# A change to a kernel

A Trainium2 kernel in raw Bass. Each change is traced through the code before it is run; then its result is given, and at the end why.

## The inputs

From the reference program:

~~~python
D_MODEL = 1024
BATCH = 1
SEQ = 256
DEPTH = 1
CTX_LEN = 256
GRID_W = 64
D_MIX = D_MODEL
RW_WIDTH = D_MIX // 2
RW_HEAD = 64
RW_HEADS = RW_WIDTH // RW_HEAD
DECAY_LORA = 64
AAA_LORA = 64
MLA_WIDTH = D_MIX - RW_WIDTH
MLA_HEADS = 8
QK_NOPE = 64
QK_ROPE = 32
QK_DIM = QK_NOPE + QK_ROPE
V_HEAD = MLA_WIDTH // MLA_HEADS
Q_LORA = 384
KV_LORA = 256
AXIS_DIM = QK_ROPE // 2
ROPE_THETA = 10000.0
Q_BLOCK = 128
NORM_EPS = 1e-6
LNX_EPS = 64e-5
ATTN_SCALE = QK_DIM ** -0.5
N_SHIFT = 3 * RW_WIDTH + 2 * DECAY_LORA + 2 * AAA_LORA
MLA_LAT = Q_LORA + KV_LORA + QK_ROPE
D_IN = N_SHIFT + RW_WIDTH + MLA_LAT + MLA_WIDTH
SPLITS = (N_SHIFT, N_SHIFT + RW_WIDTH, N_SHIFT + RW_WIDTH + MLA_LAT)
DEPTH_2 = 2
CHUNK = 64
SSM_WIDTH = D_MODEL // 4
SSM_GROUP = 16
SSM_GROUPS = SSM_WIDTH // SSM_GROUP
SSM_STATE = 64
GMLP_WIDTH = D_MODEL // 4
GMLP_HEADS = 4
GMLP_HEAD_DIM = GMLP_WIDTH // GMLP_HEADS
GMLP_WINDOW = 128
DIFF_WIDTH = D_MODEL // 2
DIFF_HEADS = 4
CONV_WIDTH = 3
def setup_inputs(seed=0):
    out = dict(first_inputs(seed))
    for name, value in second_inputs(seed + 1).items():
        if name != "x":
            out[name + "_2"] = value
    return out
def setup_inputs(seed=0):
    import zlib
    import numpy as np
    out = dict(_drawn_inputs(seed))
    spreads = {}
    factors = {'rw_w2': 8.0,
     'rw_a0': 7.277,
     'rw_kk': 5.737,
     'rw_ka': 6.059,
     'rw_lnx_g': 4.962,
     'rw_lnx_b': 8.0,
     'mla_q_norm_g': 8.0,
     'mla_kv_norm_g': 8.0,
     'mla_w_uq': 2.908,
     'ssm_a_re_2': 64.0,
     'ssm_a_im_2': 29.216,
     'ssm_log_dt_2': 29.504,
     'ssm_b_re_2': 40.856,
     'ssm_b_im_2': 43.128,
     'ssm_c_re_2': 40.608,
     'ssm_c_im_2': 41.2,
     'ssm_b_glu_2': 43.393,
     'gmlp_v_g_2': 5.746,
     'gmlp_b_s_2': 5.228,
     'q_norm_g_2': 4.509,
     'k_norm_g_2': 4.938,
     'subln_g_2': 4.937,
     'ffn_norm_g_2': 3.231,
     'conv_b_2': 3.173}
    for name, (base, spread) in spreads.items():
        noise = np.random.default_rng([zlib.crc32(name.encode()), seed]).standard_normal(out[name].shape)
        drawn = base * np.exp(spread * noise) if base else spread * noise
        out[name] = jnp.asarray(drawn.astype(out[name].dtype))
    for name, factor in factors.items():
        out[name] = (out[name] * factor).astype(out[name].dtype)
    return out
~~~

## The kernel

This version passes the check below. Parts that the changes do not touch are left out, as marked.

~~~python
from contextlib import ExitStack
from itertools import count as count_from
import math
import numpy as np
import concourse.bass as bass
from concourse import mybir
ALU = mybir.AluOpType
ACT = mybir.ActivationFunctionType
F32 = mybir.dt.float32
AX_X = mybir.AxisListType.X
MUL, ADD, SUB, MAX, POW = ALU.mult, ALU.add, ALU.subtract, ALU.max, ALU.pow
P = 128
D = 1024
SEQ = 256
KD = D // P
RW, HEAD, HEADS = 512, 64, 8
RB = RW // P
# ... lines 18 to 28 left out
FB = D_FF // P
# ... lines 30 to 33 left out
RING_1, RING_2 = 3, 4
# ... lines 35 to 42 left out
for table, rows in ((COLS_1, (("norm_g", 8), ("mu_prev", 14), ("mu_next", 14), ("w0", 8), ("a0", 8), ("kk", 4), ("ka", 4),
# ... lines 44 to 46 left out
    at = 0
# ... lines 48 to 52 left out
at = 0
# ... lines 54 to 96 left out
def weight_tiles(w):
    tiles = []
    def add(name, src, k, cols, at=0):
        s = src.rearrange("(k p) n -> p k n", p=P)
        half = (k + 1) // 2
# ... lines 102 to 111 stand in the diff
    add("ukv", w["mla_w_ukv"][0], 2, 1024)
    add("out_attention", w["w_out"][0, 512:1024, :], 4, 1024)
    add("out_recurrence", w["w_out"][0, 0:512, :], 4, 1024)
    fg = w["final_g"].rearrange("(o n) -> o n", o=1)
    tiles.append(("final_g", [((2048 + 512 * n, 2560 + 512 * n), None, fg[:, 512 * n:512 * n + 512].to_broadcast([P, 512])) for n in range(2)]))
    for l in range(DEPTH):
        for n, (a, b) in enumerate(((0, 256), (768, 1280), (1280, 1792), (256, 768), (1792, 2304))):
            add(("in2", l, n), w["w_in_2"][l, :, a:b], KD, b - a)
# ... lines 120 to 132 left out
PROJ = [[("w", 0, 0, 128, 512), ("a", 0, 128, 128, 512), ("g", 0, 256, 128, 256), ("g", 1, 384, 128, 256)],
# ... lines 134 to 138 left out
        [("gm", b, 128 * b, 128, 256) for b in range(4)]]
MU_BLOCK = {"r": 0, "k": 4, "v": 8, "w": 12, "a": 13}
SHIFTED = [(k, i) for tile in PROJ for k, i, *_ in tile if k in MU_BLOCK]
GATES = [(k, i) for tile in PROJ for k, i, *_ in tile if k in ("g", "gm")]
LATENTS = [(k, i) for tile in PROJ for k, i, *_ in tile if k in ("cq", "ckv", "kr")]
US = {key: n + 1 for n, key in enumerate(SHIFTED)}
ORDER = ((2, 3, 0, 1), (3, 2, 1, 0))
SCORES = [(0, (0, 1, 2, 3))] * 2 + [(1, (0, 1))] * 2 + [(1, (2, 3))] * 2
BLOCK = 32
# ... lines 148 to 154 stand in the diff
    tiles = weight_tiles(w)
    index = {name: n for n, (name, _) in enumerate(tiles)}
    first_2 = index[("in2", 0, 0)]
    slot_of, fills, replaces, owner, count = [], [], [], {}, {}
    for n, (name, _) in enumerate(tiles):
# ... lines 160 to 166 stand in the diff
        replaces.append(owner.get(s))
        owner[s] = n
    with ExitStack() as ctx:
        def sb(name, shape, dt=F32):
            return ctx.enter_context(nc.sbuf_tensor(name, shape, dt))
        con = sb("con", [P, N_CONST])
        ring = sb("ring", [P, RING_1 * SLOT])
        xc = sb("xc", [P, 4, D])
# ... lines 175 to 177 left out
        small = sb("small", [P, 512])
# ... lines 179 to 183 left out
        def take_work(at, *shape):
            n = int(np.prod(shape))
            assert at + n <= NW, (at, n)
            v = work[:, at:at + n]
            if len(shape) > 1:
                names = "abcd"[:len(shape)]
                v = v.rearrange(f"p ({' '.join(names)}) -> p {' '.join(names)}", **{k: m for k, m in zip(names, shape)})
            return v
        def C(name, n=P, rows=P):
            return con[0:rows, CONST[name]:CONST[name] + n]
        def col(name, n=1, i=0):
            a = COLS_1[name] + i
            return prm[:, a:a + n]
        bank = [ctx.enter_context(nc.psum_tensor(f"bank{b}", [P, 512], F32)) for b in range(8)]
        S = {n: ctx.enter_context(nc.semaphore(n)) for n in SEMAPHORES}
        bank_full = [ctx.enter_context(nc.semaphore(f"bank_full{b}")) for b in range(8)]
        bank_free = [ctx.enter_context(nc.semaphore(f"bank_free{b}")) for b in range(8)]
        slot_full = [ctx.enter_context(nc.semaphore(f"slot_full{s}")) for s in range(RING_2 + 2)]
        turns = {"short": 0, "long": 0}
        place = {}
        def turn(key, pool="short"):
            first, n = (0, 6) if pool == "short" else (6, 2)
            b, use = first + turns[pool] % n, turns[pool] // n
            turns[pool] += 1
            assert key not in place, key
            place[key] = (b, use + 1)
            return bank_free[b], use
        def bank_of(key):
            return bank[place[key][0]]
        def filling(key):
            return bank_full[place[key][0]], 1
        def when_full(key):
            return bank_full[place[key][0]], place[key][1]
        def emptying(key):
            return bank_free[place[key][0]], 1
        def when_empty(key):
            return bank_free[place[key][0]], place[key][1]
        vec_steps = count_from(1)
# ... lines 222 to 233 left out
        grw = take_work(9216, RB, SEQ)
        state = take_work(10240, 2, RB, 64)
        A0 = 10752
# ... lines 237 to 242 left out
        mod_rows = take_work(A0, 2 * D)
        kT = take_work(A0, HEADS, 512)
        gm = take_work(A0 + 4096, RB, SEQ)
        B0 = A0 + 5120
        hT = take_work(B0, KD, 512)
        junk = take_work(B0, D)
        xs = take_work(B0 + 4096, 4, D)
        sqk = take_work(B0 + 4096, RB, 512)
        rn = take_work(B0 + 6144, 512)
        ubuf = take_work(B0 + 8192, 2, 2, 258)
# ... lines 253 to 258 stand in the diff
        U0 = A0 + 11776
        vm = take_work(B0, 4, 512)
        qT = take_work(A0 + 7168, HEADS, SEQ)
        o_tok = take_work(A0 + 8192, 2, 512)
# ... lines 263 to 275 left out
        r_ch = take_work(A0 + 6144, 4, RB, P)
# ... lines 277 to 350 left out
        def shift_dest(key):
            kind, i = key
            return {"w": usw, "a": usa}[kind] if kind in "wa" else {"k": kb, "v": vb, "r": rb}[kind][:, i, :]
# ... lines 354 to 364 left out
        released = []
        @block.tensor
        def _(pe):
# ... lines 368 to 377 left out
            def weights_done(key=None, ins=None):
                if ins is not None:
                    ins.then_inc(S["weights_used"], 1)
                    partly[0] += 1
                released.append((bank_full[place[key][0]], place[key][1]) if ins is None else (S["weights_used"], partly[0]))
# ... lines 383 to 416 left out
            def modulation_rows(n):
                wt = weights(("ada", n), KD, 512)
                modulation_half(n, wt, 0)
                modulation_half(n, wt, 1)
            def modulation_columns(key, rows, n, ns):
                pe.wait_ge(*when_empty(("mod_row", n)))
                if n == ns[0]:
                    pe.wait_ge(*turn(key, "long"))
                b = bank_of(key)
                for m in range(4 * (n - ns[0]), 4 * (n - ns[0]) + 4):
# ... lines 427 to 433 stand in the diff
                b = bank_of(("hT", k))
# ... lines 435 to 451 stand in the diff
                    pe.wait_ge(*turn(("qT", j)))
                    b = bank_of(("qT", j))
                    for i in range(2):
# ... lines 455 to 483 left out
            def weigh_values(i):
                h, t = i // 2, i % 2
                pe.wait_ge(*when_empty(("pT", i)))
                if h == 0:
                    pe.wait_ge(*turn(("o", t), "long"))
# ... lines 489 to 512 left out
            def prepare(n):
# ... lines 514 to 520 left out
                def grams(kind, left, right):
                    for g in range(2):
                        pe.wait_ge(*turn((kind, n, g)))
# ... lines 524 to 577 left out
            def join_quarters(p):
# ... lines 579 to 583 left out
                for il in range(2):
                    for m in range(HEADS):
                        col = 32 * (8 * il + m)
# ... lines 587 to 599 left out
                for il in range(2):
                    for m in range(HEADS):
                        col = 32 * (8 * il + m)
# ... lines 603 to 689 left out
            def read_state(n):
# ... lines 691 to 695 left out
                for g in range(2):
# ... lines 697 to 699 left out
                    for j in range(4):
                        h = 2 * j + g
                        ins = mm(b[:, 64 * h:64 * h + 64], r_ch[lo:lo + 64, n - 4, j, :], state[lo:lo + 64, d, j, :],
# ... lines 703 to 705 left out
                    elif i == 3:
                        ins.then_inc(*filling(("y", c)))
            def project(wt, block):
                kind, i, off, rows, toks = block
# ... lines 710 to 717 stand in the diff
                if ks[0] == 0:
                    pe.wait_ge(*turn(("kr", 0)))
                b = bank_of(("kr", 0))
                for k in ks:
                    for t in range(4):
                        ins = mm(b[32 * t:32 * t + 32, 0:P], wt[:, k, 384:416], hT[:, k, P * t:P * t + P], start=(k == 0), stop=(k == KD - 1))
                if ks[-1] == KD - 1:
# ... lines 725 to 743 left out
            def spread_lengths(ks):
                pe.wait_ge(*when_empty("rn_T"))
                for k in ks:
                    pe.wait_ge(*turn(("kk_x", k)))
                    b = bank_of(("kk_x", k))
                    mm(b[:, :], C("expand", 512, 8)[:, P * k:P * k + P], rn[0:8, :], start=True, stop=True).then_inc(*filling(("kk_x", k)))
            def latent_sums(cs):
# ... lines 751 to 754 left out
                for c in cs:
                    sq, blocks, t = (sq_q, 3, c) if c < 2 else (sq_kv, 2, c - 2)
                    for k in range(blocks):
                        ins = mm(b[:, c:c + 1], sq[:, k, P * t:P * t + P], C("ones", 1), start=(k == 0), stop=(k == blocks - 1))
                if cs[-1] == 5:
                    ins.then_inc(*filling("lat_ssq"))
            for n in range(4):
                blocks = PROJ[n]
# ... lines 763 to 772 stand in the diff
                    at = 0
                    for l in range(DEPTH):
                        for j, rows in enumerate((COLS_2A["all"], COLS_2B["all"])):
                            ins = tr(b[:, at:at + rows], prow2[0:rows, 2 * l + j, :], ident[0:rows, 0:rows])
                            at += rows
                    ins.then_inc(*filling("prm2"))
            wt = weights(("in", 4), KD, 512)
            for t, block in enumerate(PROJ[4]):
# ... lines 781 to 1216 left out
        def _(act):
            A = nc.scalar
            for j, name in enumerate(("c", "c_ctx")):
                src = w[name].rearrange("a (k p) -> (a k) p", p=P) if name == "c" else w[name].rearrange("(k p) -> k p", p=P)
                act.dma_start(crow[8 * j:8 * j + 8, :], src).then_inc(S["crow"], 16)
# ... lines 1222 to 1226 left out
            for name, src in rows.items():
                n = src.shape[0] // P
                act.dma_start(prow[COLS_1[name]:COLS_1[name] + n, :], src.rearrange("(k p) -> k p", p=P)).then_inc(S["params_1"], 16)
            act.wait_ge(S["crow"], 32)
            A.activation(cth[0:16, :], crow[0:16, :], ACT.Tanh, scale=0.5).then_inc(S["c_tanh"], 1)
            def take_row(n):
                act.wait_ge(*when_full(("mod_row", n)))
                b = bank_of(("mod_row", n))
                A.activation(mod_rows[:, 512 * n:512 * n + 512], b[:, :], ACT.Copy).then_inc(*emptying(("mod_row", n)))
            act.wait_ge(S["x_in"], 32)
# ... lines 1237 to 1257 stand in the diff
            sq_done = 0
            for n, blocks in enumerate(PROJ[:6]):
                for at, (kind, i, off, rows_, toks) in enumerate(blocks if n < 5 else (blocks[0], blocks[1], blocks[3], blocks[2])):
                    if n == 4:
                        act.wait_ge(*when_full(("vtok", at)))
                        b = bank_of(("vtok", at))
                        A.activation(vtok[:, at, :], b[:, :], ACT.Copy).then_inc(*emptying(("vtok", at)))
                    key = (kind, i)
                    act.wait_ge(*when_full(key))
                    b = bank_of(key)
                    if kind in MU_BLOCK:
                        m = MU_BLOCK[kind] + i
                        if shifted >= 2:
# ... lines 1271 to 1286 stand in the diff
                    else:
                        lat, sq, g = (lat_q, sq_q, "q_g") if kind == "cq" else (lat_kv, sq_kv, "kv_g")
                        A.activation(lat[:, i, 0:toks], b[:, 0:toks], ACT.Copy, scale=col(g, 1, i))
                        A.activation(sq[:, i, 0:toks], b[:, 0:toks], ACT.Square).then_inc(*emptying(key))
                    if kind == "v":
                        act.wait_ge(S["kkf"], i + 1)
                        A.activation(sqk[:, i, :], kk[:, i, :], ACT.Square).then_inc(S["kk_sq"], 1)
            def gate_tanh(i):
                q = len(GATES) - 4 + i
                act.wait_ge(*when_full(GATES[q]))
                act.wait_ge(*when_empty(GATES[q - 2]))
                A.activation(gtmp[:, q % 2, :], bank_of(GATES[q])[:, 0:SEQ], ACT.Tanh, scale=0.5).then_inc(S["g_tanh"], 1)
# ... lines 1299 to 1313 left out
            def growths(n):
                d = n % 2
                act.wait_ge(S["decays"], n + 1)
                A.activation(small[:, 8 * n:8 * n + 8], small[:, 132 + 8 * d:140 + 8 * d], ACT.Exp, scale=-0.5 * DECAY).then_inc(S["ends"], 1)
                A.activation(E0, LL if d == 0 else thws[1], ACT.Exp, scale=0.5 * DECAY if d == 0 else -0.5 * DECAY).then_inc(S["e_made"], 1)
                if n:
                    act.wait_ge(*when_full(("at", n - 1)))
                A.activation(a_ch, thws[0] if d == 0 else LL, ACT.Exp, scale=-0.5 * DECAY if d == 0 else 0.5 * DECAY).then_inc(S["a_made"], 1)
            def read_growths(n):
                d = n % 2
                A.activation(r_ch[:, n - 4], LL if d == 0 else thws[1], ACT.Exp, scale=-0.5 * DECAY if d == 0 else 0.5 * DECAY).then_inc(S["r_grown"], 1)
            def take_blocks(n):
                for g in range(2):
# ... lines 1327 to 1332 left out
                    A.activation(nt_sb[:, 4 * g:4 * g + 4, :].rearrange("p a b -> p (a b)"), b[:, :], ACT.Copy).then_inc(*emptying(key))
            def take_products(n):
# ... lines 1335 to 1337 left out
                A.activation(factor(n)[:, :, 0:64].rearrange("p (g j) c -> p j g c", g=2), b[:, :].rearrange("p (j g c) -> p j g c", j=4, g=2), ACT.Copy).then_inc(*emptying(key))
                if n < 6:
                    for key, dst in (("bt", b_tok(n)), ("kt", k_tok(n))):
                        act.wait_ge(*when_full((key, n)))
                        b = bank_of((key, n))
                        A.activation(dst, b[:, :], ACT.Copy).then_inc(*emptying((key, n)))
            def take_keyed_values(n):
# ... lines 1345 to 1347 left out
                A.activation(factor(n)[:, :, 64:128], b[:, :].rearrange("p (m c) -> p m c", m=8), ACT.Copy).then_inc(*emptying(key))
# ... lines 1349 to 1373 left out
            def take_keys_values(t, j):
                act.wait_ge(*when_full(("kv", t, j)))
                b = bank_of(("kv", t, j))
                src = b[:, :].rearrange("p (h n) -> p h n", h=4)
# ... lines 1378 to 1522 left out
            for l in range(DEPTH):
# ... lines 1524 to 1622 left out
                def score_weights(n):
# ... lines 1624 to 1628 left out
                    for a, h in enumerate(heads):
                        q = 8 * t + 4 * c + h
                        ins = A.activation(probs[t][:, h, c, :], b[:, keys * a:keys * a + keys], ACT.Exp,
                                           bias=small[:, 16 + q:17 + q], scale=1.0, accum_out=small[:, 32 + q:33 + q])
# ... lines 1633 to 1648 left out
                for j in range(2):
                    act.wait_ge(*when_full(("doT", l, j)))
                    b = bank_of(("doT", l, j))
                    A.activation(mixT[:, 4 + 2 * j:6 + 2 * j, :].rearrange("p a b -> p (a b)"), b[:, :], ACT.Copy, scale=small[:, 366:367]).then_inc(*emptying(("doT", l, j)))
# ... lines 1653 to 1657 left out
                def gelu_part(m):
                    act.wait_ge(S["gelu_in"], FB * l + m + 1)
                    A.activation(ge[:, m % 2, 1, :], ge[:, m % 2, 0, :], ACT.Tanh, scale=GELU_C).then_inc(S["gelu_tanh"], 1)
                for m in range(FB):
# ... lines 1662 to 1664 left out
                    for half in range(2):
                        ins = A.activation(cv[:, m % 2, half, :], hp[:, m % 2, half, 2:SEQ + 2], ACT.Identity, scale=k2(l, "conv2", 1, FB * half + m),
                                           bias=k2(l, "conv_b", 1, FB * half + m))
# ... lines 1668 to 1672 left out
        def _(vec):
            V = nc.vector
            TS, TT, STT, TC = V.tensor_scalar, V.tensor_tensor, V.scalar_tensor_tensor, V.tensor_copy
# ... lines 1676 to 1680 left out
            STT(out=crow[0:16, :], in0=cth[0:16, :], scalar=1.0, in1=crow[0:16, :], op0=ADD, op1=MUL).then_inc(S["c_silu"], 1)
            vec.wait_ge(*when_full("ccol"))
            b = bank_of("ccol")
            vec.wait_ge(S["cc_zero"], 1)
            TS(cc[:, :, 0:2], b[:, 0:16].rearrange("p (j k) -> p k j", j=2), 0.5, None, MUL).then_inc(*emptying("ccol"))
            vec.wait_ge(S["x_in"], 32)
            for t in range(2, 4):
                STT(out=xs[:, t, :], in0=xc[:, t, :], scalar=1.0, in1=xc[:, t, :], op0=MUL, op1=MUL, accum_out=small[:, 112 + t:113 + t]).then_inc(S["ssq_ctx"], 1)
            vec.wait_ge(S["ssq_ctx"], 2)
            vec.wait_ge(S["ssq"], 2)
            TS(small[:, 116:120], small[:, 112:116], 1.0 / D, EPS, MUL, ADD).then_inc(S["var_1"], 1)
            def take_row(n, dst):
                vec.wait_ge(*when_full(("mod_row", n)))
                b = bank_of(("mod_row", n))
                TC(dst, b[:, :]).then_inc(*emptying(("mod_row", n)))
            vec.wait_ge(S["rstd_1"], 1)
            for t in range(4):
                TS(xs[:, t, :], xc[:, t, :], small[:, 116 + t:117 + t], None, MUL).then_inc(S["xs"], 1)
            for k in range(1, KD, 2):
                vec.wait_ge(*when_full(("hT", k)))
                b = bank_of(("hT", k))
                TC(hT[:, k, :], b[:, :]).then_inc(*emptying(("hT", k)))
            vec.wait_ge(*when_full("prm"))
            b = bank_of("prm")
            TC(prm[:, 0:COLS_1["all"]], b[:, 0:COLS_1["all"]]).then_inc(*emptying("prm"))
            vec.wait_ge(*when_empty("prm"))
            TT(small[:, 72:86], col("mu_prev", 14), col("mu_next", 14), ADD).then_inc(S["vec_step"], 1)
            vec.wait_ge(S["vec_step"], next(vec_steps))
            TS(small[:, 72:86], small[:, 72:86], -1.0, 1.0, MUL, ADD).then_inc(S["vec_step"], 1)
            vec.wait_ge(S["vec_step"], next(vec_steps))
            TS(small[:, 88:104], col("w0", 16), 0.5, None, MUL).then_inc(S["vec_step"], 1)
            vec.wait_ge(S["vec_step"], next(vec_steps))
# ... lines 1713 to 1737 stand in the diff
                    key = (kind, i)
                    if kind in MU_BLOCK:
                        m, segs = MU_BLOCK[kind] + i, toks // SEQ
                        vec.wait_ge(*when_empty(key))
                        dst = shift_dest(key)[:, 0:toks].rearrange("p (s n) -> p s n", s=segs)
                        u = ubuf[:, shifted % 2, 0:segs, :]
                        STT(out=dst, in0=u[:, :, 0:SEQ], scalar=col("mu_prev", 1, m), in1=dst, op0=MUL, op1=ADD).then_inc(S["vec_step"], 1)
                        vec.wait_ge(S["vec_step"], next(vec_steps))
                        STT(out=dst, in0=u[:, :, 2:SEQ + 2], scalar=col("mu_next", 1, m), in1=dst, op0=MUL, op1=ADD).then_inc(S["us"], 1)
                        shifted += 1
                        if kind == "k":
# ... lines 1749 to 1760 stand in the diff
                if blocks is PROJ[3]:
                    vec.wait_ge(*when_full("kk_len"))
                    b = bank_of("kk_len")
                    TS(small[:, 256:288], b[:, 0:32], 1e-24, None, MAX).then_inc(*emptying("kk_len"))
            take_row(4, gate_rows[:, 0:512])
            vec.wait_ge(*when_full("rn_T"))
            b = bank_of("rn_T")
            TC(rn[0:8, :], b[0:8, :]).then_inc(*emptying("rn_T"))
            for k in range(RB):
                vec.wait_ge(*when_full(("kk_x", k)))
                b = bank_of(("kk_x", k))
                TT(kk[:, k, :], kk[:, k, :], b[:, :], MUL).then_inc(*emptying(("kk_x", k)))
# ... lines 1773 to 1779 stand in the diff
                v = v.rearrange("p h (a f n) -> p h a f n", a=2, f=2)
                cs, sn = (C(name, 32)[:, 16 * t:16 * t + 16].rearrange("p (o a n) -> p o a n", o=1, a=2).to_broadcast([P, n, 2, 8]) for name in ("cos_ax", "sin_ax"))
                r = [rtmp[:, q, 0:16 * n].rearrange("p (h a n) -> p h a n", h=n, a=2) for q in range(4)]
# ... lines 1783 to 1806 left out
            def take_outputs():
                for j in range(2):
                    vec.wait_ge(*when_full(("oT", j)))
                    b = bank_of(("oT", j))
                    STT(out=mixT[:, 4 + 2 * j:6 + 2 * j, :].rearrange("p a b -> p (a b)"), in0=b[:, :], scalar=0.5,
                        in1=gm[:, 2 * j:2 * j + 2, :].rearrange("p a b -> p (a b)"), op0=MUL, op1=MUL).then_inc(*emptying(("oT", j)))
            def masked(dst, key, mask):
                vec.wait_ge(*when_full(key))
                b = bank_of(key)
                TT(dst, b[:, :].rearrange("p (a b) -> p a b", a=4), rep(C(mask), 4), MUL).then_inc(*emptying(key))
# ... lines 1817 to 1822 left out
            def center(n):
                d = n % 2
                dec = small[:, 132 + 8 * d:140 + 8 * d]
                TC(dec[:, 0:4], LL[:, :, 63]).then_inc(S["vec_step"], 1)
# ... lines 1827 to 1832 left out
                STT(out=thw, in0=LL, scalar=-1.0, in1=thw, op0=ADD, op1=SUB).then_inc(S["decays"], 1)
            def rates(n):
# ... lines 1835 to 1841 left out
                STT(out=b_ch, in0=thas[n % 2], scalar=1.0, in1=kk[:, :, tok], op0=ADD, op1=MUL).then_inc(S["vec_step"], 1)
# ... lines 1843 to 1846 left out
                if n >= 4:
                    if n < 6:
                        TC(kds[:, :, tok], k_ch).then_inc(S["vec_step"], 1)
# ... lines 1850 to 2020 left out
            def maxima_between(step):
                at = (3, 4, 8, 10, 12, 14, 16, 18, 21, 23, 24, 26, 28, 30, 34, 37)
# ... lines 2023 to 2183 left out
                V.tensor_reduce(mean, y0, AX_X, ADD).then_inc(S["vec_step"], 1)
# ... lines 2185 to 2189 left out
                V.tensor_reduce(var, q3, AX_X, ADD).then_inc(S["vec_step"], 1)
# ... lines 2191 to 2237 left out
            for l in range(DEPTH):
# ... lines 2239 to 2295 left out
                    V.tensor_reduce(small[:, a:a + 8], sq2[:, t, :].rearrange("p (h n) -> p h n", h=8), AX_X, ADD).then_inc(S["qk_sum"], 1)
# ... lines 2297 to 2391 left out
                    V.tensor_reduce(small[:, a:a + 4], rot.rearrange("p a b -> p (a b)").rearrange("p (h n) -> p h n", h=4), AX_X, ADD).then_inc(S["vec_step"], 1)
# ... lines 2393 to 2450 left out
                def gate_part(m):
                    vec.wait_ge(S["gelu_tanh"], FB * l + m + 1)
                    p = m % 2
                    STT(out=ge[:, p, 1, :], in0=ge[:, p, 1, :], scalar=1.0, in1=cv[:, p, 0, :], op0=ADD, op1=MUL).then_inc(S["vec_step"], 1)
                    vec.wait_ge(S["vec_step"], next(vec_steps))
                    STT(out=actT[:, m, :], in0=ge[:, p, 1, :], scalar=0.5, in1=cv[:, p, 1, :], op0=MUL, op1=MUL).then_inc(S["act_T"], 1)
# ... lines 2457 to 2491 left out
        @block.gpsimd
        def _(pool):
            G = nc.gpsimd
# ... lines 2495 to 2500 stand in the diff
            G.memset(ubuf[:, :, :, SEQ + 1], 0.0).then_inc(S["pads"], 1)
            pool.wait_ge(S["first_consts"], 16)
            pool.wait_ge(S["var_1"], 1)
            rsqrt(small[:, 116:120], small[:, 116:120]).then_inc(S["rstd_1"], 1)
# ... lines 2505 to 2507 left out
            rsqrt(small[:, 126:132], small[:, 120:126]).then_inc(S["rstd_lat"], 1)
            off_steps = count_from(1)
            for n in range(8):
# ... lines 2511 to 2513 left out
                if d == 0:
# ... lines 2515 to 2517 left out
                    for q in range(4):
                        rows = slice(32 * q, 32 * q + 32)
                        G.tensor_copy(sq_c[rows, :].rearrange("p (t n) -> p n t", t=32)[:, first_instance(n):first_instance(n) + 8, :], nt_sb[rows, :, rows]).then_inc(S["off_step"], 1)
                        pool.wait_ge(S["off_step"], next(off_steps))
                for half in range(2):
                    lo, hi = 64 * half + 32 * d, 64 * half + 32 * (1 - d)
                    G.tensor_copy(offs[p][lo:lo + 32, il, :, 0:32], nt_sb[lo:lo + 32, :, hi:hi + 32]).then_inc(S["off_step"], 1)
                    pool.wait_ge(S["off_step"], next(off_steps))
                lo, hi = 64 * d, 64 * (1 - d)
                G.tensor_copy(offs[p][lo:lo + 64, il, :, 32:96], nt_sb[lo:lo + 64, :, hi:hi + 64]).then_inc(S["off_made"], 1)
                pool.wait_ge(S["off_made"], n + 1)
            def raw_angles(l):
                pool.wait_ge(S["u_theta"], l + 1)
                G.tensor_tensor(ang, small[:, 448:456].rearrange("p (c o) -> p c o", o=1).to_broadcast([P, ST, SEQ]),
                                     C("time", SEQ).rearrange("p (o n) -> p o n", o=1).to_broadcast([P, ST, SEQ]), MUL).then_inc(S["angle_raw"], 1)
# ... lines 2533 to 2538 left out
            rsqrt(small[:, 244:248], small[:, 240:244]).then_inc(S["rstd_f"], 1)
            for l in range(DEPTH):
                if l:
                    raw_angles(l)
                    pool.wait_ge(S["var_a"], 2 * l)
                    rsqrt(small[:, 258:260], small[:, 256:258]).then_inc(S["scale_a"], 1)
                def heads_rstd(i):
                    pool.wait_ge(S["qk_var"], 4 * l + i + 1)
                    rsqrt(small[:, 296 + 8 * i:304 + 8 * i], small[:, 264 + 8 * i:272 + 8 * i]).then_inc(S["qk_rstd"], 1)
                for s in range(ST):
                    if s in (2, 4, 6):
                        heads_rstd(s // 2 - 1)
                    pool.wait_ge(S["scanned"], ST * l + s + 1)
                    if s >= 4:
                        pool.wait_ge(S["rotated_used"], (ST - 1) * l + s - 3)
                    elif s >= 2:
                        pool.wait_ge(S["rotated"], 2 * (ST * l + s))
                    g = gs[:, s % 2, :]
                    G.tensor_tensor(turned_states[s % 4][:, 0, :], g, csc[:, s, 1:3, :].rearrange("p a b -> p (a b)"), MUL).then_inc(S["rotated"], 1)
                    G.tensor_tensor(turned_states[s % 4][:, 1, :], g, csc[:, s, 0:2, :].rearrange("p a b -> p (a b)"), MUL).then_inc(S["rotated"], 1)
# ... lines 2559 to 2566 left out
                rsqrt(small[:, 258:260], small[:, 256:258]).then_inc(S["scale_a"], 1)
                G.memset(hp[:, :, :, 0:2], 0.0).then_inc(S["hp_pads"], 1)
# ... lines 2569 to 2584 left out
                        sp.dma_start(tile[r:r + src.shape[0], :], src).then_inc(S["params_2"], 16)
# ... lines 2586 to 2664 left out
~~~

## The check

Each version is built for the chip and then run in the instruction-level simulator with its race detector on. The run must end, and the outputs must be finite and agree with the reference within bounds. A version can fail by a data race, a semaphore race, a deadlock, NaN or inf, wrong values, a read of memory that it has not written, or a refusal by the build. The simulator fills memory that was never written with NaN and refuses most reads of bytes that still belong to an earlier tile. The race detector takes semaphore waits and drains, with what follows from them, as order. Queue order serves between TensorE's matmuls and transposes, except in the row-tile case below; on another engine it does not order a compute instruction's write after an earlier compute instruction's read, whatever the distance. It also counts as data races, when nothing orders them, two engines on one PSUM bank and 32-partition quadrant, reads included; two matmuls from different row tiles of one tiling mode into one bank and quadrant; and two Pool instructions in which different Q7 cores both read or both write the same 16 partitions, the cores being counted from each operand's start partition. A wait on an engine's compute instruction covers its earlier compute instructions. Most reads of SBUF or PSUM bytes last written under another tensor's name are refused, padding included.

## Change 1, to the kernel above

~~~diff
--- before.py
+++ after.py
@@ -102,10 +102,13 @@
         tiles.append((name, [((at, at + half * cols), (half, cols), s[:, 0:half, :]), ((at + half * cols, at + k * cols), (k - half, cols), s[:, half:k, :])]))
     def add_ada(n):
         add(("ada", n), w["ada_w"][0, :, 512 * n:512 * n + 512], KD, 512)
-    for n in range(4):
+    for n in (2, 3):
         add_ada(n)
     for n, (a, b) in enumerate(((1536, 2048), (512, 1024), (1024, 1536), (0, 512), (2048, 2560), (2560, 2976), (2976, 3488))):
         add(("in", n), w["w_in"][0, :, a:b], KD, b - a)
+        if n == 0:
+            add_ada(0)
+            add_ada(1)
         if n in (4, 5):
             add_ada(n)
     add("uq", w["mla_w_uq"][0], 3, 768, SLOT - 3 * 768)
@@ -148,7 +151,7 @@
 SEMAPHORES = """a_bar_sc act_T cc_zero first_consts hT_even hT_odd ssq_ctx angle angle_raw b_spread a_made bk_ch block_T bonus_in c0 c_masked cv_made c_silu c_tanh consts crow d_bias d_hat
  d_rstd d_var d_w decays derived dt_exp e_made ends g_tanh gelu_in gelu_tanh h0 hp_pads k_tok kk_rn kk_sq kkf
  lam_exp lam_sum lora lw_in k_rate maps_used m_bias mix_gmlp mix_rw mix_ssm mod_cols off_made off_step out_done p2_load pads
- params_1 params_2 q_tok qk_rot qk_rstd qk_sum qk_taken qk_turned qk_var r_ch r_grown rk_used rotated rotated_used rstd_1 rstd_f rstd_lat scale_a scanned
+ params_1 params_2 q_tok qk_rot qk_rstd qk_sum qk_taken qk_turned qk_var r_ch r_grown rk_used rotated rotated_used rstd_1 rstd_f rstd_lat scale_a scanned shift_cols late_bias late_gates
  sine ssq ssq_a ssq_f t64_diag turns_abs t_inv tables u_theta us var_1 var_a var_f vec_step vg_n vg_rstd vg_var weights_used
  x1 x_again x_in xs y_cubic y_gelu y_half y_hat y_rstd y_tanh y_var z_f""".split()
 def build(nc, w, consts, out):
@@ -160,7 +163,7 @@
         if n >= first_2:
             s = (3, 1, 0, 2)[(n - first_2) % RING_2]
         else:
-            s = {"uq": 2, "ukv": RING_2 + 1, "out_attention": RING_2, "out_recurrence": 1, "final_g": 2}.get(name, n % RING_1)
+            s = {"uq": 2, "ukv": RING_2 + 1, "out_attention": RING_2, "out_recurrence": 1, "final_g": 2}.get(name, n % RING_1 if n > 4 else (n + 2) % RING_1)
         slot_of.append(s)
         count[s] = count.get(s, 0) + 1
         fills.append(count[s])
@@ -253,6 +256,7 @@
         gtmp = take_work(B0 + 9224, 2, SEQ)
         crow, cth = take_work(B0 + 9736, P), take_work(B0 + 9864, P)
         cc = turned[:, :].rearrange("p (k n) -> p k n", k=KD)
+        shift_c = take_work(A0 + 11776 + 6400, 256).rearrange("p (k n) -> p k n", k=KD)
         prow = take_work(B0 + 9992, P)
         prow2 = take_work(B0 + 10120, 4, P)
         lora = take_work(29576, 2, 512)
@@ -427,7 +431,7 @@
                     ins = mm(b[:, 2 * m:2 * m + 2], rows[:, P * m:P * m + P], C("row_sel", 2), start=True, stop=True)
                 if n == ns[-1]:
                     ins.then_inc(*filling(key))
-            modulation_rows(0)
+            modulation_rows(2)
             pe.wait_ge(S["xs"], 4)
             for k in range(KD):
                 pe.wait_ge(*turn(("hT", k)))
@@ -435,17 +439,13 @@
                 for t in range(4):
                     ins = tr(b[:, P * t:P * t + P], xs[:, t, P * k:P * k + P], ident)
                 ins.then_inc(*filling(("hT", k)))
-            modulation_rows(1)
-            modulation_columns("mod", mod_rows, 0, range(4))
-            modulation_rows(2)
-            modulation_columns("mod", mod_rows, 1, range(4))
+            modulation_rows(3)
+            modulation_columns("mod_scale", mod_rows[:, D:2 * D], 2, range(2, 4))
+            modulation_columns("mod_scale", mod_rows[:, D:2 * D], 3, range(2, 4))
             pe.wait_ge(S["params_1"], 16 * 13)
             pe.wait_ge(*turn("prm"))
             b = bank_of("prm")
             tr(b[:, 0:COLS_1["all"]], prow[0:COLS_1["all"], :], ident[0:COLS_1["all"], 0:COLS_1["all"]]).then_inc(*filling("prm"))
-            modulation_columns("mod", mod_rows, 2, range(4))
-            modulation_rows(3)
-            modulation_columns("mod", mod_rows, 3, range(4))
             def query_heads(pairs):
                 pe.wait_ge(S["q_tok"], 2)
                 for j in pairs:
@@ -710,8 +710,8 @@
                 pe.wait_ge(*turn((kind, i)))
                 b = bank_of((kind, i))
                 for k in range(KD):
-                    if kind == "w":
-                        pe.wait_ge(S[("hT_even", "hT_odd")[k % 2]], k // 2 + 1)
+                    if (kind, i) in (("w", 0), ("k", 0)):
+                        pe.wait_ge(S[("hT_even", "hT_odd")[k % 2]], k // 2 + (1 if kind == "w" else 5))
                     ins = mm(b[0:rows, 0:toks], wt[:, k, off:off + rows], hT[:, k, 0:toks], start=(k == 0), stop=(k == KD - 1))
                 ins.then_inc(*filling((kind, i)))
             def key_rope_part(wt, ks):
@@ -763,10 +763,30 @@
                 wt = weights(("in", n), KD, 512)
                 for i, block in enumerate(blocks):
                     project(wt, block)
+                    if n == 0 and i % 2:
+                        modulation_rows(i // 2)
                     if n == 3 and i in (1, 2):
                         key_lengths((2 * i - 2, 2 * i - 1))
-                weights_done(blocks[-1][0:2])
                 if n == 0:
+                    for i in range(2):
+                        modulation_columns("mod_shift", mod_rows, i, range(2))
+                    pe.wait_ge(S["shift_cols"], 1)
+                    pe.wait_ge(*turn("bias_row", "long"))
+                    b = bank_of("bias_row")
+                    for half in range(2):
+                        for q in range(4):
+                            ins = mm(b[32 * q:32 * q + 32, :], shift_c[:, 2 * q + half, :], wt[:, 2 * q + half, :], start=(half == 0), stop=(half == 1))
+                    ins.then_inc(*filling("bias_row"))
+                    released.insert(index[("in", 0)], (bank_full[place["bias_row"][0]], place["bias_row"][1]))
+                    pe.wait_ge(*when_empty("bias_row"))
+                    pe.wait_ge(*turn("bias", "long"))
+                    b = bank_of("bias")
+                    for m in range(4):
+                        ins = mm(b[:, 2 * m:2 * m + 2], mod_rows[:, D + P * m:D + P * m + P], C("row_sel", 2), start=True, stop=True)
+                    ins.then_inc(*filling("bias"))
+                else:
+                    weights_done(blocks[-1][0:2])
+                if n == 1:
                     pe.wait_ge(S["params_2"], 16 * 24)
                     pe.wait_ge(*turn("prm2"))
                     b = bank_of("prm2")
@@ -1237,21 +1257,32 @@
             for t in range(2):
                 A.activation(junk, xc[:, t, :], ACT.Square, accum_out=small[:, 112 + t:113 + t]).then_inc(S["ssq"], 1)
                 act.wait_ge(S["ssq"], t + 1)
-            take_row(0)
+            take_row(2)
             for k in range(0, KD, 2):
                 act.wait_ge(*when_full(("hT", k)))
                 b = bank_of(("hT", k))
                 A.activation(hT[:, k, :], b[:, :], ACT.Copy).then_inc(*emptying(("hT", k)))
-            take_row(1)
-            take_row(2)
             take_row(3)
             act.wait_ge(S["mod_cols"], 1)
             for k in range(0, KD, 2):
                 act.wait_ge(*when_empty(("hT", k)))
                 for j in range(2):
                     h = hT[:, k, SEQ * j:SEQ * j + SEQ]
-                    ins = A.activation(h, h, ACT.Identity, bias=small[:, 32 + 8 * j + k:33 + 8 * j + k], scale=small[:, 16 + 8 * j + k:17 + 8 * j + k])
+                    ins = A.activation(h, h, ACT.Copy, scale=small[:, 16 + 8 * j + k:17 + 8 * j + k])
                 ins.then_inc(S["hT_even"], 1)
+            take_row(0)
+            take_row(1)
+            act.wait_ge(S["shift_cols"], 1)
+            act.wait_ge(*when_full(("g", 1)))
+            for k in range(0, KD, 2):
+                act.wait_ge(S["hT_even"], k // 2 + 1)
+                for j in range(2):
+                    h = hT[:, k, SEQ * j:SEQ * j + SEQ]
+                    ins = A.activation(h, h, ACT.Identity, bias=small[:, 32 + 8 * j + k:33 + 8 * j + k])
+                ins.then_inc(S["hT_even"], 1)
+                if k == 2:
+                    act.wait_ge(*when_full("bias_row"))
+                    A.activation(mod_rows[:, D:D + 512], bank_of("bias_row")[:, :], ACT.Copy).then_inc(*emptying("bias_row"))
             act.wait_ge(S["pads"], 1)
             act.wait_ge(S["c0"], 1)
             shifted = gated = 0
@@ -1271,16 +1302,28 @@
                             act.wait_ge(S["us"], shifted - 1)
                         segs = toks // SEQ
                         src = b[:, 0:toks].rearrange("p (s n) -> p s n", s=segs)
-                        A.activation(ubuf[:, shifted % 2, 0:segs, 1:SEQ + 1], src, ACT.Copy)
-                        A.activation(shift_dest(key), b[:, 0:toks], ACT.Identity, scale=small[:, 72 + m:73 + m]).then_inc(*emptying(key))
+                        if n == 0:
+                            act.wait_ge(S["late_bias"], 1)
+                            for j in range(2):
+                                A.activation(ubuf[:, shifted % 2, j, 1:SEQ + 1], src[:, j, :], ACT.Identity, bias=small[:, 384 + 2 * at + j:385 + 2 * at + j])
+                                ins = A.activation(shift_dest(key)[:, SEQ * j:SEQ * j + SEQ], src[:, j, :], ACT.Identity, scale=small[:, 72 + m:73 + m],
+                                                   bias=small[:, 392 + 2 * at + j:393 + 2 * at + j])
+                            ins.then_inc(*emptying(key))
+                        else:
+                            A.activation(ubuf[:, shifted % 2, 0:segs, 1:SEQ + 1], src, ACT.Copy)
+                            A.activation(shift_dest(key), b[:, 0:toks], ACT.Identity, scale=small[:, 72 + m:73 + m]).then_inc(*emptying(key))
                         shifted += 1
                         if kind == "w":
                             act.wait_ge(S["us"], US[key])
                             A.activation(usw, usw, ACT.Tanh).then_inc(S["lw_in"], 1)
                     elif kind in ("g", "gm"):
                         if gated >= 2:
-                            act.wait_ge(*when_empty(GATES[gated - 2]))
-                        A.activation(gtmp[:, gated % 2, :], b[:, 0:SEQ], ACT.Tanh, scale=0.5).then_inc(S["g_tanh"], 1)
+                            act.wait_ge(S["late_gates"], gated - 1) if gated < 4 else act.wait_ge(*when_empty(GATES[gated - 2]))
+                        if n == 0:
+                            A.activation(grw[:, i, :], b[:, 0:SEQ], ACT.Identity, bias=small[:, 384 + 2 * at:385 + 2 * at])
+                            A.activation(gtmp[:, gated % 2, :], b[:, 0:SEQ], ACT.Tanh, scale=0.5, bias=small[:, 396 + i:397 + i]).then_inc(*emptying(key))
+                        else:
+                            A.activation(gtmp[:, gated % 2, :], b[:, 0:SEQ], ACT.Tanh, scale=0.5).then_inc(S["g_tanh"], 1)
                         gated += 1
                     elif kind == "kr":
                         A.activation(krT[:, 0:P], b[:, 0:P], ACT.Copy).then_inc(*emptying(key))
@@ -1713,25 +1756,44 @@
             TS(small[:, 104:108], col("ka", 4), 0.5, None, MUL).then_inc(S["vec_step"], 1)
             vec.wait_ge(S["vec_step"], next(vec_steps))
             TS(small[:, 108:112], col("ka", 4), -0.5, 1.0, MUL, ADD).then_inc(S["c0"], 1)
-            vec.wait_ge(*when_full("mod"))
-            b = bank_of("mod")[:, 0:32].rearrange("p (m j) -> p j m", j=2)
+            vec.wait_ge(*when_full("mod_scale"))
+            b = bank_of("mod_scale")[:, 0:16].rearrange("p (m j) -> p j m", j=2)
             for j in range(2):
-                TT(small[:, 32 + 8 * j:40 + 8 * j], b[:, j, 0:8], col("ada_b", 8), ADD).then_inc(S["vec_step"], 1)
-                vec.wait_ge(S["vec_step"], next(vec_steps))
-                ins = TT(small[:, 16 + 8 * j:24 + 8 * j], b[:, j, 8:16], col("ada_b", 8, 8), ADD)
-            ins.then_inc(*emptying("mod"))
-            vec.wait_ge(*when_empty("mod"))
-            STT(out=small[:, 16:24], in0=small[:, 16:24], scalar=1.0, in1=col("norm_g", 8), op0=ADD, op1=MUL).then_inc(S["vec_step"], 1)
-            vec.wait_ge(S["vec_step"], next(vec_steps))
-            ins = STT(out=small[:, 24:32], in0=small[:, 24:32], scalar=1.0, in1=col("norm_g", 8), op0=ADD, op1=MUL)
+                ins = TT(small[:, 16 + 8 * j:24 + 8 * j], b[:, j, :], col("ada_b", 8, 8), ADD)
+            ins.then_inc(*emptying("mod_scale"))
+            vec.wait_ge(*when_empty("mod_scale"))
+            for j in range(2):
+                ins = STT(out=small[:, 16 + 8 * j:24 + 8 * j], in0=small[:, 16 + 8 * j:24 + 8 * j], scalar=1.0, in1=col("norm_g", 8), op0=ADD, op1=MUL)
             ins.then_inc(S["mod_cols"], 1)
             vec.wait_ge(S["mod_cols"], 1)
             for k in range(1, KD, 2):
                 vec.wait_ge(*when_empty(("hT", k)))
                 for j in range(2):
                     h = hT[:, k, SEQ * j:SEQ * j + SEQ]
-                    ins = TS(h, h, small[:, 16 + 8 * j + k:17 + 8 * j + k], small[:, 32 + 8 * j + k:33 + 8 * j + k], MUL, ADD)
+                    ins = TS(h, h, small[:, 16 + 8 * j + k:17 + 8 * j + k], None, MUL)
                 ins.then_inc(S["hT_odd"], 1)
+            vec.wait_ge(*when_full("mod_shift"))
+            vec.wait_ge(S["cc_zero"], 1)
+            b = bank_of("mod_shift")[:, 0:16].rearrange("p (m j) -> p j m", j=2)
+            for j in range(2):
+                TT(shift_c[:, :, j], b[:, j, :], col("ada_b", 8), ADD)
+                ins = TT(small[:, 32 + 8 * j:40 + 8 * j], b[:, j, :], col("ada_b", 8), ADD)
+            ins.then_inc(S["shift_cols"], 1)
+            vec.wait_ge(S["shift_cols"], 1)
+            vec.wait_ge(*when_full(("g", 1)))
+            for k in range(1, KD, 2):
+                vec.wait_ge(S["hT_odd"], k // 2 + 1)
+                for j in range(2):
+                    h = hT[:, k, SEQ * j:SEQ * j + SEQ]
+                    ins = TS(h, h, small[:, 32 + 8 * j + k:33 + 8 * j + k], None, ADD)
+                ins.then_inc(S["hT_odd"], 1)
+            vec.wait_ge(*when_full("bias"))
+            TC(small[:, 384:392], bank_of("bias")[:, 0:8]).then_inc(*emptying("bias"))
+            vec.wait_ge(*when_empty("bias"))
+            for at in range(2):
+                m = MU_BLOCK["wa"[at]]
+                TS(small[:, 392 + 2 * at:394 + 2 * at], small[:, 384 + 2 * at:386 + 2 * at], small[:, 72 + m:73 + m], None, MUL)
+            TS(small[:, 396:398], small[:, 388:392].rearrange("p (i j) -> p j i", j=2)[:, 0, :], 0.5, None, MUL).then_inc(S["late_bias"], 1)
             shifted = gated = 0
             for blocks in PROJ[:5]:
                 for kind, i, off, rows_, toks in blocks:
@@ -1749,12 +1811,16 @@
                             vec.wait_ge(S["us"], US[key])
                             TS(kk[:, i, :], kb[:, i, :], col("kk", 1, i), None, MUL).then_inc(S["kkf"], 1)
                     elif kind in ("g", "gm"):
-                        vec.wait_ge(*when_full(key))
-                        b = bank_of(key)
                         gated += 1
-                        vec.wait_ge(S["g_tanh"], gated)
-                        STT(out=(grw if kind == "g" else gm)[:, i, :], in0=gtmp[:, (gated - 1) % 2, :], scalar=1.0, in1=b[:, 0:SEQ], op0=ADD, op1=MUL).then_inc(*emptying(key))
-                if blocks is PROJ[0]:
+                        if gated <= 2:
+                            vec.wait_ge(*when_empty(key))
+                            STT(out=grw[:, i, :], in0=gtmp[:, gated - 1, :], scalar=1.0, in1=grw[:, i, :], op0=ADD, op1=MUL).then_inc(S["late_gates"], 1)
+                        else:
+                            vec.wait_ge(*when_full(key))
+                            b = bank_of(key)
+                            vec.wait_ge(S["g_tanh"], gated - 2)
+                            STT(out=(grw if kind == "g" else gm)[:, i, :], in0=gtmp[:, (gated - 1) % 2, :], scalar=1.0, in1=b[:, 0:SEQ], op0=ADD, op1=MUL).then_inc(*emptying(key))
+                if blocks is PROJ[1]:
                     vec.wait_ge(*when_full("prm2"))
                     b = bank_of("prm2")
                     TC(prm2[:, 0:430], b[:, 0:430]).then_inc(*emptying("prm2"))
@@ -1773,7 +1839,7 @@
             def close_gate(i):
                 q = len(GATES) - 4 + i
                 vec.wait_ge(*when_full(GATES[q]))
-                vec.wait_ge(S["g_tanh"], q + 1)
+                vec.wait_ge(S["g_tanh"], q - 1)
                 STT(out=gm[:, i, :], in0=gtmp[:, q % 2, :], scalar=1.0, in1=bank_of(GATES[q])[:, 0:SEQ], op0=ADD, op1=MUL).then_inc(*emptying(GATES[q]))
             def rotate(v, t):
                 n = v.shape[1]
@@ -2495,6 +2561,7 @@
             def rsqrt(out_, in_):
                 rows, n = in_.shape
                 return G.tensor_tensor(out_, in_, C("negpow", 1, rows).to_broadcast([rows, n]), POW)
+            G.memset(shift_c, 0.0)
             G.memset(cc, 0.0).then_inc(S["cc_zero"], 1)
             G.memset(small[:, 383:384], math.pi / 2.0)
             G.memset(ubuf[:, :, :, 0], 0.0)
~~~

### Trace

1. Hunks in order.
 - Tile list: ada 2, 3 first, then in 0, ada 0, ada 1, then in 1 onward.
 - `SEMAPHORES`: three new names, `shift_cols`, `late_bias`, `late_gates`.
 - Ring slots: `(n + 2) % RING_1` for n ≤ 4.
 - `shift_c`: 256 columns of `work`, viewed as [P, 8, 32].
 - PE head: rows 2 and 3, `mod_scale` on the long pool; the old key `mod` is gone.
 - `project`: `hT` counts waited for at ("w", 0) and ("k", 0).
 - PE loop: rows 0 and 1 inside PROJ[0], then `mod_shift`, `bias_row`, `bias` on the long pool; `prm2` moves behind n = 1.
 - Scalar: `hT` is scaled, later biased; `bias_row` goes to `mod_rows[:, D:D+512]`; PROJ[0] outputs get a bias from `small[384:398]`.
 - Vector: matching changes, `shift_c` and the bias columns, first two gates through `late_gates`; `close_gate` count.
 - Pool: memset of `shift_c`.

2. Ring slots. Indices: ada2 = 0, ada3 = 1, in0 = 2, ada0 = 3, ada1 = 4, in1 = 5, in2 = 6, in3 = 7. Slots: 2, 0, 1, 2, 0, then 5 % 3 = 2, 0, 1. So ada0 replaces ada2, ada1 replaces ada3, in1 replaces ada0, in2 replaces ada1, in3 replaces in0. PE uses ada2, ada3, in0, ada0, ada1 in that order. Does `released` still match the indices? in0's entry is missing while ada0 and ada1 append, then `released.insert(index[("in", 0)], ...)` puts it at position 2. If each `modulation_rows` appends one entry (the body of `modulation_half` is left out), the list is ada2, ada3, in0, ada0, ada1. The entry waits for `bias_row` full, which follows the last read of in0's `wt`. This closes on the printed lines.

3. `shift_c`. 10752 + 11776 + 6400 = 28928, ending at 29184, below `lora` at 29576. The printed views `ubuf`, `gtmp`, `crow`, `prow`, `prow2` end at B0 + 10632 = 26504. Views past `U0` are partly left out. Who writes all 32 columns? The Pool memset precedes `G.memset(cc, 0.0).then_inc(S["cc_zero"], 1)`, and a wait on a later instruction covers it; Vector waits for `cc_zero` before writing columns 0 and 1. PE waits for `shift_cols`, which is on the last Vector TT. Initialised and ordered.

4. Arithmetic of the bias. For q = 0..3 and half = 0, 1 the rows 32q..32q+31 get the products for k = 2q and 2q+1, with `start` on half 0. Each q is its own quadrant, so the Trainium skill's PSUM page (bits cleared per bank and written quadrant) leaves the other quadrants alone. The contraction is 128 rows each time, so no two row tiles differ. Column block m goes to `small[384 + 2m + j]`: w at 384, a at 386, g at 388 and 390. `392 + 2*at + j` holds the scaled ones for w and a, 396 and 397 the halved j = 0 values of the gates. Scalar reads the same indices after `late_bias`. The values agree, given that `row_sel` sums over quadrants as for `mod_rows`; its definition is left out.

5. `hT`. First pass: four increments each of `hT_even` and `hT_odd`. ("w", 0) waits for k // 2 + 1, so 1..4. Second pass: writes wait for `when_full(("g", 1))`, the last PROJ[0] matmul group, so no PE read of the scaled-only values is still open. Increments 5..8 follow, and ("k", 0) waits for k // 2 + 5. The in-place second write waits for its own first increment. Ordered both ways.

6. Gates. Scalar fills `gtmp` 0 and 1 and increments `emptying(key)`; Vector waits for `when_empty(key)`, then increments `late_gates`. The third gate waits for `late_gates` ≥ 1, the fourth for ≥ 2, the fifth for the emptying of GATES[2]. `g_tanh` now counts from the third gate: Vector waits for `gated - 2`, `close_gate` for `q - 1` = (q + 1) - 2. Consistent.

7. Banks of the long pool. `turn` takes banks 6 and 7 alternately and waits for `bank_free[b]` ≥ use, where use counts all previous tenants. So each tenant must increment `bank_free` once. Tenants if `mod_row` is in the short pool: `mod_scale` turn 0, bank 6, use 0; `mod_shift` turn 1, bank 7, use 0; `bias_row` turn 2, bank 6, use 1; `bias` turn 3, bank 7, use 1.
 - `mod_scale`: `ins.then_inc(*emptying("mod_scale"))`. Present, so bank_free[6] = 1 and `bias_row` may start.
 - `bias_row`: Scalar's copy ends in `.then_inc(*emptying("bias_row"))`. Present.
 - `mod_shift`: Vector's read loop ends in `ins.then_inc(S["shift_cols"], 1)`. The inner `TT(shift_c[:, :, j], b[:, j, :], ...)` has no increment.
 Does any other line free `mod_shift`? The key is new with this change, and its only printed mentions are the `modulation_columns` call and Vector's `when_full` and `bank_of`. Unchanged left-out lines cannot name it.

8. Follow that to the wait. PE, after `pe.wait_ge(*when_empty("bias_row"))`, runs `pe.wait_ge(*turn("bias", "long"))`, meaning bank_free[7] ≥ 1. Nothing has raised bank_free[7]; its value is 0.
 Could `mod_row` be in the long pool instead? Its `turn` line is left out. Then the order is mod_row2 (6), mod_row3 (7), mod_scale (6), mod_row0 (7), mod_row1 (6), mod_shift (7), bias_row (6), bias (7). `bias` needs 3 and gets mod_row3 and mod_row0 only, 2. Any earlier long tenant of its bank, `ccol` included, adds one to both the use count and the increments. Between `mod_shift` and `bias` there is exactly one other tenant, so with two banks `bias` always lands on `mod_shift`'s bank and is one increment short.

9. What else stops. PE never issues the `bias` matmuls. Vector stands at `vec.wait_ge(*when_full("bias"))`, before `late_bias`. Scalar takes the `hT` biases and the `bias_row` copy, then stands at `act.wait_ge(S["late_bias"], 1)`. No engine can raise `bank_free` for the missing tenant.

10. Does an earlier failure come first? `mod_rows[:, D:D+512]` is overwritten by Scalar after `bias_row` full; its last PE read was the row-2 columns of `mod_scale`, which PE issued earlier and which Scalar's `mod_cols` wait already covers. Short pool: the tenants before the stall are released by `take_row`, the `hT` copies and Vector's reads of `ccol` and `prm`, with w, a, g0 and g1 on distinct banks while held (`ccol` 0, row2 1, hT 2,3,4,5,0,1,2,3, row3 4, prm 5, w 0, a 1, row0 2, g0 3, g1 4, row1 5, if `mod_row` and `ccol` are short). No cycle forms there. `ACT.Copy` with an AP scale matches the existing latent copies. `small[384:398]` is touched by no engine before the stall, in the printed lines.

11. Weighing. The missing release of `mod_shift` is certain on every schedule and is met before any PROJ[0] output is taken out. No race or uninitialised read shows up ahead of it in the printed lines; the left-out tenants past `U0` are only a small doubt. The forecast is that PE waits for ever on the bank meant for `bias`, with Vector and Scalar waiting behind it.

Verdict before the run: it deadlocks (chance of passing: 3 in 100).

### Result

The version deadlocked.

~~~text
DeadlockException: Deadlock detected!
simulate(): machine quiescent with 40 timeline(s) still parked — deadlock:
  core 0 I-220: parked on SemWait { wait: SyncWait { sync_type: semaphore, id: 223, ant_name: Some("bank_free7"), wait_mode: sem_ge_imm, wait_value: Some(1), wait_reg: None }, receive_overhead_ns: 29 }
  core 0 I-4403: parked on SemWait { wait: SyncWait { sync_type: semaphore, id: 176, ant_name: Some("late_bias"), wait_mode: sem_ge_imm, wait_value: Some(1), wait_reg: None }, receive_overhead_ns: 8 }
  core 0 I-5715: parked on SemWait { wait: SyncWait { sync_type: semaphore, id: 215, ant_name: Some("bank_full7"), wait_mode: sem_ge_imm, wait_value: Some(2), wait_reg: None }, receive_overhead_ns: 7 }
[cut]
~~~

## Trying a fix

Steps 7 and 8 found this fault: `bank_free7` is awaited at 1 for `bias`, because `mod_shift` is never emptied. `late_bias` and `bank_full7` at 2 are the waits of step 9. The repair must let Vector's last read of `mod_shift` release it; the rest of the message is cut.

~~~diff
--- before.py
+++ after.py
@@ -152,5 +152,5 @@
  d_rstd d_var d_w decays derived dt_exp e_made ends g_tanh gelu_in gelu_tanh h0 hp_pads k_tok kk_rn kk_sq kkf
  lam_exp lam_sum lora lw_in k_rate maps_used m_bias mix_gmlp mix_rw mix_ssm mod_cols off_made off_step out_done p2_load pads
- params_1 params_2 q_tok qk_rot qk_rstd qk_sum qk_taken qk_turned qk_var r_ch r_grown rk_used rotated rotated_used rstd_1 rstd_f rstd_lat scale_a scanned shift_cols late_bias late_gates
+ params_1 params_2 q_tok qk_rot qk_rstd qk_sum qk_taken qk_turned qk_var r_ch r_grown rk_used rotated rotated_used rstd_1 rstd_f rstd_lat scale_a scanned late_bias late_gates
  sine ssq ssq_a ssq_f t64_diag turns_abs t_inv tables u_theta us var_1 var_a var_f vec_step vg_n vg_rstd vg_var weights_used
  x1 x_again x_in xs y_cubic y_gelu y_half y_hat y_rstd y_tanh y_var z_f""".split()
@@ -771,5 +771,5 @@
                     for i in range(2):
                         modulation_columns("mod_shift", mod_rows, i, range(2))
-                    pe.wait_ge(S["shift_cols"], 1)
+                    pe.wait_ge(*when_empty("mod_shift"))
                     pe.wait_ge(*turn("bias_row", "long"))
                     b = bank_of("bias_row")
@@ -1273,5 +1273,5 @@
             take_row(0)
             take_row(1)
-            act.wait_ge(S["shift_cols"], 1)
+            act.wait_ge(*when_empty("mod_shift"))
             act.wait_ge(*when_full(("g", 1)))
             for k in range(0, KD, 2):
@@ -1779,6 +1779,6 @@
                 TT(shift_c[:, :, j], b[:, j, :], col("ada_b", 8), ADD)
                 ins = TT(small[:, 32 + 8 * j:40 + 8 * j], b[:, j, :], col("ada_b", 8), ADD)
-            ins.then_inc(S["shift_cols"], 1)
-            vec.wait_ge(S["shift_cols"], 1)
+            ins.then_inc(*emptying("mod_shift"))
+            vec.wait_ge(*when_empty("mod_shift"))
             vec.wait_ge(*when_full(("g", 1)))
             for k in range(1, KD, 2):
~~~

The final Vector read now raises `bank_free7` to 1, so `bias` can be issued; the same count tells TensorE, Scalar and Vector that the shift columns exist. The later release of `bias` is ordered after this one, so the shared count should raise no semaphore race. The remaining risk is code that never ran before: left-out users of `work` near 28928 or of `small[384:398]`, and the later weight releases. Passing is likelier than not. Chance of passing: 77 in 100.

The patched version passed the check.

The run confirms that the one missing release was the fault and that no second fault hid behind it; the patched version was not run on a chip. The patch cures it: Vector's last read frees the bank, and the three waits cover the same instruction as before. It gives up no overlap and no part of the change, only the separate semaphore `shift_cols`.

## Why change 1 failed

The rule is the code's own: `turn` makes a tenant wait until every earlier tenant of its bank has released it, so each tenant must release its bank once. Before the change Vector kept it for these columns with `ins.then_inc(*emptying("mod"))`.

Semaphore waits hold an engine on the chip too, and the Trainium skill's page on debugging hangs names unsatisfiable semaphore waits as a cause of kernel hangs, so a chip would hang as well (not run).

The trace in hindsight. Steps 7 and 8 decided it, and both hold. The wait value that the message prints for the free semaphore also settles step 8's open case: neither `mod_row` nor `ccol` is in the long pool, since `bias` would otherwise wait for more than 1. Step 2 rested on the left-out `modulation_half`, step 3 on left-out views past `U0`, step 4 on the left-out `row_sel`, step 10 on unseen short-pool calls; the patched version keeps those lines and passes, which supports them but does not prove each.

To carry over. When a change adds a tenant to a rotating bank pool, check that its last reader raises the pool's free semaphore once, whatever other semaphore it signals, and that this raise does not itself depend on the bank's next tenant.
